# A change to a kernel

A Trainium2 kernel in Tile for eight cores. Each change is traced through the code before it is run; then its result is given, and at the end why.

## The inputs

From the reference program:

~~~python
D_MODEL = 1024
BATCH = 1
SEQ = 512
DEPTH = 1
HEAD_DIM = 64
ROT_DIM = HEAD_DIM // 4
ROPE_THETA = 500000.0
BLOCK = 128
A_Q_HEADS = 16
A_KV_HEADS = 4
A_WINDOW = 128
B_GROUPS = ((128, 1), (512, 4), (2048, 16))
B_NG = len(B_GROUPS)
B_HEADS_PER_GROUP = 4
B_HEADS = B_NG * B_HEADS_PER_GROUP
A_Q_W = A_Q_HEADS * HEAD_DIM
A_KV_W = A_KV_HEADS * HEAD_DIM
B_W = B_HEADS * HEAD_DIM
SPLITS = (A_Q_W, A_Q_W + A_KV_W, A_Q_W + 2 * A_KV_W, A_Q_W + 2 * A_KV_W + B_W, A_Q_W + 2 * A_KV_W + 2 * B_W)
IN_W = A_Q_W + 2 * A_KV_W + 3 * B_W
A_OUT_W = A_Q_W
B_OUT_W = B_HEADS_PER_GROUP * HEAD_DIM
N_BRANCH = 2
D_FF = ((8 * D_MODEL // 3 + 255) // 256) * 256
DN_ALPHA = (2 * DEPTH) ** 0.25
DN_BETA = (8 * DEPTH) ** -0.25
LN_EPS = 1e-5
NEG = -1e30
kernel_name = "hybrid_gated_window_dilated_encoder_layer"
_drawn_inputs = setup_float32
def setup_float32(seed: int = 0) -> dict:
    key = jax.random.key(0)
    ks = jax.random.split(key, 16)
    f32 = jnp.float32
    n = lambda k, shape, sc: jax.random.normal(k, shape, f32) * sc
    x = jax.random.normal(ks[0], (BATCH, SEQ, D_MODEL), f32)
    w_in = n(ks[1], (DEPTH, D_MODEL, IN_W), D_MODEL ** -0.5)
    col_scale = np.ones((IN_W,), np.float32)
    col_scale[SPLITS[1]:SPLITS[2]] = DN_BETA
    col_scale[SPLITS[4]:] = DN_BETA
    w_in = w_in * jnp.asarray(col_scale)
    a_sink = n(ks[2], (DEPTH, A_Q_HEADS), 0.5)
    w_gate = n(ks[3], (DEPTH, D_MODEL, N_BRANCH * D_MODEL), D_MODEL ** -0.5)
    b_gate = n(ks[4], (DEPTH, N_BRANCH * D_MODEL), 0.1)
    w_br_a = n(ks[5], (DEPTH, A_OUT_W, D_MODEL), A_OUT_W ** -0.5)
    w_br_b = n(ks[6], (DEPTH, B_OUT_W, D_MODEL), B_OUT_W ** -0.5)
    w_out = n(ks[7], (DEPTH, D_MODEL, D_MODEL), DN_BETA * D_MODEL ** -0.5)
    ln1_g = 1.0 + n(ks[8], (DEPTH, D_MODEL), 0.02)
    ln1_b = n(ks[9], (DEPTH, D_MODEL), 0.02)
    w_ff_gate = n(ks[10], (DEPTH, D_MODEL, D_FF), D_MODEL ** -0.5)
    w_ff_up = n(ks[11], (DEPTH, D_MODEL, D_FF), D_MODEL ** -0.5)
    w_ff_down = n(ks[12], (DEPTH, D_FF, D_MODEL), DN_BETA * D_FF ** -0.5)
    ln2_g = 1.0 + n(ks[13], (DEPTH, D_MODEL), 0.02)
    ln2_b = n(ks[14], (DEPTH, D_MODEL), 0.02)
    return {"x": x, "w_in": w_in, "a_sink": a_sink, "w_gate": w_gate, "b_gate": b_gate,
            "w_br_a": w_br_a, "w_br_b": w_br_b, "w_out": w_out, "ln1_g": ln1_g, "ln1_b": ln1_b,
            "w_ff_gate": w_ff_gate, "w_ff_up": w_ff_up, "w_ff_down": w_ff_down,
            "ln2_g": ln2_g, "ln2_b": ln2_b}
def setup_float32(seed=0):
    import zlib
    import numpy as np
    out = dict(_drawn_inputs(seed))
    spreads = {}
    factors = {'a_sink': 28.054,
     'w_gate': 5.626,
     'b_gate': 33.163,
     'w_br_a': 2.975,
     'w_br_b': 3.147,
     'ln1_g': 2.879,
     'ln1_b': 2.736,
     'ln2_g': 7.546,
     'ln2_b': 7.888}
    for name, (base, spread) in spreads.items():
        noise = np.random.default_rng([zlib.crc32(name.encode()), seed]).standard_normal(out[name].shape)
        drawn = base * np.exp(spread * noise) if base else spread * noise
        out[name] = __import__('jax').numpy.asarray(drawn.astype(out[name].dtype))
    for name, factor in factors.items():
        out[name] = (out[name] * factor).astype(out[name].dtype)
    return out
def setup_inputs():
    return {k: jnp.asarray(v).astype(jnp.bfloat16) for k, v in setup_float32(0).items()}
~~~

## The kernel

This version passes the check below. Parts that the changes do not touch are left out, as marked.

~~~python
import numpy as np
import ml_dtypes
import concourse.bass as bass
from concourse import mybir
BF = mybir.dt.bfloat16
F32 = mybir.dt.float32
AF = mybir.ActivationFunctionType
OP = mybir.AluOpType
AX = mybir.AxisListType
ALL = ("core_a", "core_b", "hbm")
GROUPS = [list(range(8))]
S, D = 512, 1024
ALPHA = 2.0 ** 0.25
EPS = 1e-5
NEG = -1e30
HC = ((0, 128), (256, 96), (128, 128))
ET = mybir.EngineType
ORDER = (
    "PQ RQ P1 RaQ TQ R1 P0 EQb Ra1 EQ Rc1 T1 P2 R0 Ea1 Ra0 Rc0 T0 Qa1 R2 Ea0 Ra2 Rc2 SA01 T2 Qa0 MA01 Ea2 XA01 "
    "SA10 NA01 Q0 MA10 DA01 XA10 ZA01 SA00 R4 VA01 Q1 NA10 Rc4 Ra4 DA10 MA00 ZA10 XA00 R5 T4 SA11 VA10 Ra5 g01 "
    "Rc5 E4 NA00 MA11 T5 n01 P3 DA00 E5 k01 XA11 SB0 R3 NA11 Rc3 Ra3 ZA00 DA11 T3 MB0 g00 VA00 Ea3 XB0 SA21 O0 "
    "MA21 ZA11 n00 SA20 NB0 XA21 k00 W0 SA30 MA20 g10 DB0 Gg0 NA21 VA11 XA20 DA21 NA20 Z0B0 MA30 n10 O1 DA20 "
    "V0B0 k10 Z1B0 SB1 W1 V1B0 XA30 ZA20 NA30 MB1 OB0 VA20 ZA21 SA31 WB0 VA21 g11 G0 DA30 XB1 MA31 gq0 O2 XA31 "
    "ZA30 NB1 YA0 n11 W2 DB1 TS k11 VA30 NA31 oB0 Gg1 DA31 Z1B1 Z0B1 t10 YB0 V1B1 V0B1 ZA31 OB1 t20 VA31 MX0 "
    "WB1 O3 m00 W3 WO0 G1 gq1 oB1 YA1 r_0 q_0 PM0 YB1 c10 t11 sq0 u_0 t21 ho0 MX1 hf0 HT0 m01 e00 WO1 Gb0 Ga0 "
    "r_1 FE00 q_1 PM1 FO00 c11 sq1 u_1 FO01 sl00 hf1 hm00 ho1 FO02 sl01 hm01 HT1 sl02 e01 hm02 Ga1 Gb1 "
)
ON_ACT = {"DA01", "DA11", "DB0", "E5", "W1", "W3", "WB0", "WB1", "m01"}
EA_DVE = {"Ea0", "Ea1"}
EV_DVE = {("A10", 0), ("A11", 0), ("A30", 0), ("B0", 1), ("B1", 1)}
def input_shard_spec():
    return {
        "w_gate": (None, None, ALL),
        "b_gate": (None, ALL),
        "w_ff_gate": (None, None, ALL),
        "w_ff_up": (None, None, ALL),
        "w_ff_down": (None, ALL, None),
    }
def _tables():
    bf = ml_dtypes.bfloat16
    half = 8
    inv = 500000.0 ** (-np.arange(half, dtype=np.float32) / half)
# ... lines 43 to 69 left out
def kernel(tc, ins, outs):
# ... lines 71 to 81 left out
    with tc.tile_pool(name="sb", bufs=1) as sb, tc.tile_pool(name="wk", bufs=4) as wk, \
# ... lines 83 to 85 left out
        cst = sb.tile([128, 384], BF, name="cst")
        ident = cst[:, 0:128]
        nc.sync.dma_start(out=ident, in_=d_cst[:, 0:128])
        xs = [sb.tile([128, 1024], BF, name=f"xs{i}") for i in range(4)]
        for i in range(4):
            nc.sync.dma_start(out=xs[i][:], in_=x[i * 128:(i + 1) * 128, :])
        wa = sb.tile([128, 8, 384], BF, name="wa")
        wo = sb.tile([128, 8, 448], BF, name="wo")
# ... lines 94 to 100 left out
        wg = sb.tile([128, 8, 256], BF, name="wg")
        nc.sync.dma_start(out=wg[:], in_=ins["w_gate"][0].rearrange("(j p) c -> p j c", p=128))
        bg = sb.tile([128, 256], BF, name="bg")
        nc.gpsimd.memset(bg[:], 0.0)
        nc.sync.dma_start(out=bg[0:1], in_=ins["b_gate"][:, :])
        mb = sb.tile([128, 2, 640], BF, name="mb")
        nc.sync.dma_start(out=mb[:], in_=d_mb[bass.ds(pid_s % 2, 1)].rearrange("o p (n c) -> p (o n) c", n=2))
        rn = sb.tile([128, 4, 32], F32, name="rn")
        nc.gpsimd.dma_start(out=rn[:], in_=d_rn[:, :].rearrange("p (n c) -> p n c", n=4))
        nc.gpsimd.dma_start(out=cst[:, 128:384], in_=d_cst[:, 128:384])
        ro = sb.tile([128, 2, 32], F32, name="ro")
        par_g = pid_g % 2
        nc.gpsimd.dma_start(out=ro[:], in_=d_ro[bass.ds(par_g, 1)].rearrange("o p (n c) -> p (o n) c", n=2))
        sink = sb.tile([128, 2], BF, name="sink")
        nc.gpsimd.dma_start(
            out=sink[:], in_=ins["a_sink"][0:1, bass.ds(pid_g * 2, 2)].broadcast_to([128, 2]))
        pair = sb.tile([128, 128], F32, name="pair")
        xr = sb.tile([128, 2, 256], BF, name="xr")
        lnp = {nm: sb.tile([128, 256], BF, name=nm) for nm in ("ln1_g", "ln1_b", "ln2_g", "ln2_b")}
        def load_rows():
            for p in range(2):
                nc.sync.dma_start(out=xr[:, p, :],
                                  in_=x[bass.ds(pid_s * 32 + 256 * p, 32), :].rearrange("t (c f) -> c t f", c=4))
            nc.sync.dma_start(out=pair[:], in_=d_pair[:, :])
            for nm, t in lnp.items():
                nc.sync.dma_start(out=t[:],
                                  in_=ins[nm][0:1, :].rearrange("o (c f) -> c o f", c=4).broadcast_to([4, 32, 256]))
        wbb = sb.tile([128, 4, 1024], BF, name="wbb")
        wba = [sb.tile([128, 4, 1024], BF, name=f"wba{i}") for i in range(2)]
# ... lines 130 to 132 left out
        warm = sb.tile([128, 512], BF, name="warm")
        nc.vector.memset(warm[:], 0.0)
        epst = sb.tile([128, 2], F32, name="epst")
        nc.vector.memset(epst[:, 0:1], 0.0)
        nc.vector.memset(epst[:, 1:2], EPS)
        mhalf = sb.tile([128, 1], F32, name="mhalf")
        nc.vector.memset(mhalf[:], -0.5)
        ones = sb.tile([128, 128], BF, name="ones")
        nc.vector.memset(ones[:], 0.0)
        nc.vector.memset(ones[0:1], 1.0)
        xT = sb.tile([128, 8, 512], BF, name="xT")
        stn = sb.tile([128, 4, 256], BF, name="stn")
        sto = sb.tile([128, 2, 512], BF, name="sto")
        vp = sb.tile([128, 4, 320], BF, name="vp")
        vpB = sb.tile([128, 2, 2, 128], BF, name="vpB")
# ... lines 148 to 151 left out
        qaT = sb.tile([128, 2, 512], BF, name="qaT")
        kT = sb.tile([128, 512], BF, name="kT")
        qb0T = sb.tile([128, 2, 128], BF, name="qb0T")
        qbT = sb.tile([128, 2, 2, 2, 128], BF, name="qbT")
        nc.vector.memset(qaT[64:128], 0.0)
        nc.gpsimd.memset(qbT[:], 0.0)
        kbT = sb.tile([128, 2, 128], BF, name="kbT")
        oo = [sb.tile([128, 8, 48], BF, name=f"oo{p}") for p in range(2)]
        rec = [sb.tile([128, 8, 48], BF, name=f"rec{p}") for p in range(2)]
        oBn = [sb.tile([128, 4, 32], BF, name=f"oBn{p}") for p in range(2)]
        gsb = sb.tile([128, 2, 2, 256], BF, name="gsb")
        gtmp = [sb.tile([32, 8, 256], BF, name=f"gtmp{p}") for p in range(2)]
        gq = sb.tile([128, 2, 2, 256], BF, name="gq")
        with tc.tile_pool(name="ps", bufs=2, space=bass.MemoryType.PSUM) as pp:
            NB = {"pj": 2, "S": 3, "PT": 2, "PO": 1}
            def bank(nm="pj", dt=F32, n=512):
                return pp.tile([128, 2048 // (4 if dt == F32 else 2)], dt, name=nm, bufs=NB[nm])
            def keep_warm(n, tag="PO"):
                ps = bank(tag)
                for _ in range(n):
                    nc.tensor.matmul(ps[:], lhsT=warm[:, 0:128], rhs=warm[:], start=True, stop=True)
            keep_warm(8)
            for i in range(4):
                pt = bank(("S", "PT", "S", "PT")[i], dt=BF)
                for k in range(8):
                    nc.tensor.transpose(pt[:, k * 128:(k + 1) * 128], xs[i][:, k * 128:(k + 1) * 128], ident)
                src = pt[:].rearrange("p (k t) -> p k t", k=8)
                dst = xT[:, :, i * 128:(i + 1) * 128]
                nc.vector.tensor_copy(dst[:, 0:4], src[:, 0:4])
                nc.scalar.copy(dst[:, 4:8], src[:, 4:8])
            gps, gth = {}, {}
            dum = wk.tile([128, 2], F32, name="dum")
            def op_g(p, q):
                ps = gps[p, q] = bank("PT")
                lw = xT[:, :, p * 256:(p + 1) * 256].rearrange("p k (m q) -> p k q m", q=2)
                for k in range(8):
                    nc.tensor.matmul(ps[:, 0:256], lhsT=lw[:, k, q], rhs=wg[:, k, :], start=(k == 0), stop=False)
                nc.tensor.matmul(ps[:, 0:256], lhsT=ones[:, :], rhs=bg[:, :], start=False, stop=True)
            def op_n(p, q):
                gth[p, q] = wk.tile([128, 256], F32, name="th", bufs=2)
                nc.scalar.activation(gth[p, q][:], gps[p, q][:, 0:256], AF.Tanh, scale=0.5)
            def op_k(p, q):
                nc.gpsimd.tensor_scalar(gsb[:, p, q], gth[p, q][:], 0.5, 0.5, op0=OP.mult, op1=OP.add)
            def send_g(p):
                with tc.collective(replica_groups=GROUPS, shared_outs=[gtmp[p][:]], sems=1, stream=f"g{p}") as cc:
                    inc = cc.remote_dma_broadcast_einops(gtmp[p][:], gsb[:, p], remote_sem=cc.sems[0],
                                                         rearrange="R (S a) q f -> S (a q) R f")
                    cc.wait_inc(cc.sems[0], inc, acquire=[gtmp[p][:]])
            def op_gq(p):
                for cq in range(4):
                    nc.vector.tensor_copy(gq[cq * 32:cq * 32 + 32, p],
                                          gtmp[p][:].rearrange("t (b c) f -> t c b f", b=2)[:, cq])
            rot = {}
            def rope(n, ps, nseg, tab):
                seg = ps[:, 0:nseg * 64].rearrange("p (s d) -> p s d", d=64)
                ta, tb = rot[n] = [wk.tile([128, 5, 16], F32, name=nm) for nm in ("ta", "tb")]
                bc = lambda a, b: tab[:, a:b].unsqueeze(1).broadcast_to([128, nseg, b - a])
                nc.vector.tensor_tensor(ta[:, 0:nseg], seg[:, :, 0:16], bc(0, 16), op=OP.mult)
                nc.vector.tensor_tensor(tb[:, 0:nseg, 0:8], seg[:, :, 8:16], bc(16, 24), op=OP.mult)
                nc.vector.tensor_tensor(tb[:, 0:nseg, 8:16], seg[:, :, 0:8], bc(24, 32), op=OP.mult)
            def op_Rc(n):
                ta, tb = rot[n]
                for sl, dv in nat_dests(n) if n < 4 else own_dests(n - 4):
                    nc.vector.tensor_tensor(dv[:, :, 0:16], ta[:, sl], tb[:, sl], op=OP.add)
            def rope_tail(ps, nseg, dests):
                seg = ps[:, 0:nseg * 64].rearrange("p (s d) -> p s d", d=64)
                for sl, dv in dests:
                    nc.scalar.copy(dv[:, :, 16:64], seg[:, sl, 16:64])
            wout = [sb.tile([128, 2, 1024], BF, name=f"wout{i}") for i in range(4)]
            def load_wout(i):
                nc.sync.dma_start(out=wout[i][:], in_=ins["w_out"][0][i * 256:(i + 1) * 256].rearrange("(j p) c -> p j c", p=128))
# ... lines 223 to 225 left out
            wgu = sb.tile([128, 8, 736], BF, name="wgu")
            wfd = sb.tile([128, 3, 1024], BF, name="wfd")
            def load_ff(p):
                if p == 0:
                    nc.gpsimd.tensor_copy(wout[3][0:1, 0, 0:2], oo[0][0:1, 7, 46:48])
                    load_wout(3)
                    load_rows()
                elif p == 1:
                    nc.gpsimd.tensor_copy(wgu[0:1, 0, 0:2], oo[1][0:1, 7, 46:48])
                    nc.sync.dma_start(out=wgu[:, :, 0:352], in_=ins["w_ff_gate"][0].rearrange("(j p) c -> p j c", p=128))
                    nc.sync.dma_start(out=wgu[:, :, 384:736], in_=ins["w_ff_up"][0].rearrange("(j p) c -> p j c", p=128))
                else:
                    nc.scalar.copy(wfd[0:1, 0, 0:2], rows[1].st[0:1, 0:2])
                    for hc, (o, m) in enumerate(HC):
                        nc.sync.dma_start(out=wfd[0:m, hc, :], in_=ins["w_ff_down"][0][o:o + m])
            pj, tr = {}, {}
            TR = "PO"
            def nat_dests(n):
                return [(slice(0, 2), stn[:, n, 128:256].rearrange("p (h d) -> p h d", d=64))]
            def own_dests(e):
                sv = sto[:, e].rearrange("p (s d) -> p s d", d=64)
                return [(slice(0, 2), sv[:, 1:3]), (slice(2, 5), sv[:, 5:8])]
            def op_PQ():
                ps = pj["q"] = bank()
                for n in range(4):
                    for k in range(8):
                        nc.tensor.matmul(ps[:, n * 128:n * 128 + 128], lhsT=xT[:, k, n * 128:(n + 1) * 128],
                                         rhs=wa[:, k, 0:128], start=(k == 0), stop=(k == 7), skip_group_check=True)
            def op_RQ():
                seg = pj["q"][:].rearrange("p (n s d) -> p n s d", n=4, d=64)
                ta = wk.tile([128, 4, 2, 16], F32, name="taq", bufs=1)
                tb = wk.tile([128, 4, 2, 16], F32, name="tbq", bufs=1)
                bc = lambda a, b: rn[:, :, a:b].unsqueeze(2).broadcast_to([128, 4, 2, b - a])
                nc.vector.tensor_tensor(ta[:], seg[:, :, :, 0:16], bc(0, 16), op=OP.mult)
                nc.vector.tensor_tensor(tb[:, :, :, 0:8], seg[:, :, :, 8:16], bc(16, 24), op=OP.mult)
                nc.vector.tensor_tensor(tb[:, :, :, 8:16], seg[:, :, :, 0:8], bc(24, 32), op=OP.mult)
                dq = stn[:, :, 0:128].rearrange("p n (s d) -> p n s d", d=64)
                nc.vector.tensor_tensor(dq[:, :, :, 0:16], ta[:], tb[:], op=OP.add)
            def op_RaQ():
                nc.scalar.copy(stn[:, :, 0:128].rearrange("p n (s d) -> p n s d", d=64)[:, :, :, 16:64],
                               pj["q"][:].rearrange("p (n s d) -> p n s d", n=4, d=64)[:, :, :, 16:64])
            def op_TQ():
                pt = tr["q"] = bank(TR, dt=BF)
                for n in range(4):
                    nc.tensor.transpose(pt[:, n * 128:(n + 1) * 128], stn[:, n, 0:128], ident)
            def op_EQ(h):
                cp(False, qaT[0:64, h], tr["q"][h * 64:h * 64 + 64, 0:512], 0.125)
            def op_P(n):
                ps = pj[n] = bank()
                for k in range(8):
                    nc.tensor.matmul(ps[:, 0:256], lhsT=xT[:, k, n * 128:(n + 1) * 128], rhs=wa[:, k, 128:384],
                                     start=(k == 0), stop=(k == 7))
            def op_R(n):
                if n < 4:
                    rope(n, pj[n], 2, rn[:, n])
                else:
                    rope(n, pj[n], 5, ro[:, n - 4])
            def op_Ra(n):
                if n < 4:
                    rope_tail(pj[n], 2, nat_dests(n))
                    nc.scalar.copy(vp[:, n, 64:320].rearrange("p (s d) -> p s d", d=128)[:, :, 0:64],
                                   pj[n][:, 128:256].rearrange("p (s d) -> p s d", d=64))
                else:
                    rope_tail(pj[n], 5, own_dests(n - 4))
                    nc.scalar.copy(vpB[:, n - 4, :, 0:64], pj[n][:, 320:448].rearrange("p (g d) -> p g d", d=64))
            def op_T(n):
                pt = tr[n] = bank(TR, dt=BF)
                if n < 4:
                    nc.tensor.transpose(pt[:, 0:128], stn[:, n, 128:256], ident)
                else:
                    for m in range(4):
                        nc.tensor.transpose(pt[:, m * 128:(m + 1) * 128], sto[:, n - 4, m * 128:(m + 1) * 128], ident)
            def op_E(n):
                act = f"E{n}" in ON_ACT
                e = n - 4
                for h in range(3):
                    dst = qb0T if h == 0 else qbT[:, h - 1, :, e]
                    cp(act, dst[:, :, e * 64:e * 64 + 64],
                       tr[n][:, h * 128:(h + 1) * 128].rearrange("p (q t) -> p q t", q=2), 0.125)
                cp(act, kbT[:, e], tr[n][:, 384:512])
            def op_Ea(n):
                cp(f"Ea{n}" not in EA_DVE, kT[:, n * 128:(n + 1) * 128], tr[n][:, 0:128])
            par = pid_p % 2
            xo = xT[:].rearrange("q k (v e p) -> q k p e v", e=2, p=2)
            def op_Qa(e):
                pj[4 + e] = bank()
                own_mm(e, 0, 192)
            def op_Q(e):
                own_mm(e, 192, 448)
            def own_mm(e, a, b):
                for k in range(8):
                    nc.tensor.matmul(pj[4 + e][:, a:b], rhs=wo[:, k, a:b], start=(k == 0), stop=(k == 7),
                                     lhsT=xo[:, k, bass.ds(par, 1), e, :].rearrange("q o v -> q (o v)"),
                                     skip_group_check=True)
            class Chain:
                t = None
                def __init__(self):
                    self.pt = {}
            def mk_a(b, h):
                c = Chain()
                lo, hi = max(b - 1, 0), min(b + 1, 3)
                c.nb, c.lo, c.b, c.h = hi - lo + 1, lo, b, h
                c.w = c.nb * 128
                c.kind, c.name = "A", f"A{b}{h}"
                def s():
                    ps = bank("S")
                    w = c.w
                    c.ps = [(ps, w + 1)]
                    nc.tensor.matmul(ps[:, 0:w], lhsT=qaT[:, h, b * 128:(b + 1) * 128],
                                     rhs=kT[:, lo * 128:(hi + 1) * 128], start=True, stop=False, skip_group_check=True)
                    if lo < b:
                        nc.tensor.matmul(ps[:, 0:128], lhsT=ident, rhs=cst[:, 128:256], start=False, stop=False,
                                         skip_group_check=True)
                    if hi > b:
                        nc.tensor.matmul(ps[:, w - 128:w], lhsT=ident, rhs=cst[:, 256:384], start=False, stop=False,
                                         skip_group_check=True)
                    nc.tensor.matmul(ps[:, w:w + 1], lhsT=ident, rhs=sink[:, h:h + 1], start=False, stop=True,
                                     skip_group_check=True)
                c.s = s
                return c
            def mk_b(p):
                c = Chain()
                c.p_, c.nb, c.kind, c.name = p, 5, "B", f"B{p}"
                def s():
                    p0, p1 = bank("S"), bank("S")
                    nc.tensor.matmul(p0[:, 0:384], lhsT=qb0T[:, p], rhs=kT[:, p * 128:p * 128 + 384], start=True,
                                     stop=False)
                    nc.tensor.matmul(p0[:, 0:384], lhsT=ident, rhs=mb[:, p, 0:384], start=False, stop=True)
                    nc.tensor.matmul(p1[:, 0:256], lhsT=ident, rhs=mb[:, p, 384:640], start=True, stop=False,
                                     skip_group_check=True)
                    for g in range(2):
                        for e in range(2):
                            nc.tensor.matmul(p1[:, g * 128:g * 128 + 128], lhsT=qbT[:, g, p, e], rhs=kbT[:, e],
                                             start=False, stop=(g == 1 and e == 1), skip_group_check=True)
                    c.ps = [(p0, 384), (p1, 256)]
                c.s = s
                return c
            def st_max(c):
                c.mx = wk.tile([128, 8], F32, name="mx", bufs=6)
                for i, (ps, w) in enumerate(c.ps):
                    nc.vector.tensor_reduce(c.mx[:, i:i + 1], ps[:, 0:w], axis=AX.X, op=OP.max, negate=True)
                if len(c.ps) == 2:
                    nc.vector.tensor_tensor(c.mx[:, 0:1], c.mx[:, 0:1], c.mx[:, 1:2], op=OP.min)
            def st_exp(c):
                c.p = wk.tile([128, 640], BF, name="pexp", bufs=4)
                o = 0
                for i, (ps, w) in enumerate(c.ps):
                    nc.scalar.activation(c.p[:, o:o + w], ps[:, 0:w], AF.Exp, bias=c.mx[:, 0:1],
                                         accum_out=c.mx[:, 2 + i:3 + i])
                    o += w
            def st_rec(c):
                if len(c.ps) == 2:
                    nc.vector.tensor_tensor(c.mx[:, 2:3], c.mx[:, 2:3], c.mx[:, 3:4], op=OP.add)
                nc.vector.reciprocal(c.mx[:, 4:5], c.mx[:, 2:3])
            def st_dg(c):
                c.dg = wk.tile([128, 128], BF, name="dg")
                cp("D" + c.name in ON_ACT, c.dg[:], ident, c.mx[:, 4:5])
            def st_pt(c, g):
                n = c.nb if c.kind == "A" else 3 - g
                pt = c.pt[g] = bank("PT")
                for m in range(n):
                    nc.tensor.matmul(pt[:, m * 128:(m + 1) * 128], lhsT=c.p[:, (3 * g + m) * 128:(3 * g + m + 1) * 128],
                                     rhs=c.dg[:], start=True, stop=True)
            def st_ev(c, g):
                if c.t is None:
                    c.t = wk.tile([128, 5, 128], BF, name="ptT", bufs=4)
                n = c.nb if c.kind == "A" else 3 - g
                sv = c.pt[g][:, 0:n * 128].rearrange("p (m q) -> p m q", q=128)
                if (c.name, g) in EV_DVE:
                    nc.vector.tensor_copy(c.t[:, 3 * g:3 * g + n], sv)
                else:
                    nc.scalar.copy(c.t[:, 3 * g:3 * g + n], sv)
            def st_pv(c, prev):
                po = c.po = bank("PO")
                if c.kind == "A":
                    for d in (prev, c):
                        for m in range(d.nb):
                            nc.tensor.matmul(po[:, 0:128], lhsT=vp[:, d.lo + m, 64 - 64 * d.h:192 - 64 * d.h],
                                             rhs=d.t[:, m], start=(d.h == 0 and m == 0),
                                             stop=(d.h == 1 and m == d.nb - 1))
                else:
                    for m in range(3):
                        nc.tensor.matmul(po[:, 0:128], lhsT=vp[:, c.p_ + m, 192:320], rhs=c.t[:, m], start=(m == 0),
                                         stop=False, skip_group_check=True)
                    for g in range(2):
                        for e in range(2):
                            nc.tensor.matmul(po[:, e * 64:e * 64 + 64], lhsT=vpB[:, e, g],
                                             rhs=c.t[:, 3 + g, e * 64:e * 64 + 64], start=False, stop=(g == 1),
                                             skip_group_check=True)
            def cp(act, out, in_, scale=None):
                if act:
                    nc.scalar.activation(out, in_, AF.Copy, scale=1.0 if scale is None else scale)
                elif scale is None:
                    nc.vector.tensor_copy(out, in_)
                else:
                    nc.vector.tensor_scalar(out, in_, scale, None, op0=OP.mult)
            def st_oe(c, act):
                if c.kind == "A":
                    p, g = c.b // 2, c.b % 2
                    cp(act, oo[p][:, g * 4:g * 4 + 4, 0:32], c.po[:, 0:128].rearrange("p (s t) -> p s t", t=32))
                else:
                    cp(act, oo[c.p_][:, :, 32:48].rearrange("d s (v e) -> d s e v", e=2),
                       c.po[:, 0:128].rearrange("d (e s v) -> d s e v", e=2, s=8))
            def send_o(p):
                with tc.collective(replica_groups=GROUPS, shared_outs=[rec[p][:]], sems=1, stream=f"o{p}") as cc:
                    inc = cc.remote_dma_broadcast_einops(rec[p][:], oo[p][:], remote_sem=cc.sems[0],
                                                         rearrange="R p S t -> S p R t")
                    cc.wait_inc(cc.sems[0], inc, acquire=[rec[p][:]])
            hmine = [[sb.tile([128, 4, 32], BF, name=f"hmine{p}{h}") for h in range(2)] for p in range(2)]
            hall = [[sb.tile([128, 8, 4, 32], BF, name=f"hall{p}{h}") for h in range(2)] for p in range(2)]
            h1f = sb.tile([128, 2, 256], F32, name="h1f")
            class Row:
                pass
            def rn_r(c, res, y):
                c.st = wk.tile([128, 8], F32, name="st")
                c.r = wk.tile([128, 256], F32, name="lnr", bufs=2)
                nc.vector.scalar_tensor_tensor(c.r[:], res, ALPHA, y, op0=OP.mult, op1=OP.add, accum_out=c.st[:, 0:1])
            def rn_sq(c):
                sq = wk.tile([128, 256], F32, name="lnsq", bufs=2)
                nc.scalar.activation(sq[:], c.r[:], AF.Square, accum_out=c.st[:, 1:2])
            def rn_pm(c, pm):
                c.pm = pm
                parts = [c.st, c.st2] if hasattr(c, "st2") else [c.st]
                for i, st in enumerate(parts):
                    nc.tensor.matmul(pm[:, 0:2], lhsT=pair[:], rhs=st[:, 0:2], start=(i == 0),
                                     stop=(i == len(parts) - 1))
            def rn_c1(c):
                nc.vector.tensor_tensor(c.st[:, 2:4], c.pm[:, 0:2], epst[:], op=OP.add)
                nc.vector.scalar_tensor_tensor(c.st[:, 4:5], c.st[:, 2:3], c.st[:, 2:3], c.st[:, 3:4], op0=OP.mult,
                                               op1=OP.subtract, reverse1=True)
            def rn_rstd(c):
                nc.gpsimd.tensor_tensor(c.st[:, 6:7], c.st[:, 4:5], mhalf[:], op=OP.pow)
            def rn_u(c, g):
                c.u = wk.tile([128, 256], F32, name="lnu", bufs=2)
                nc.vector.scalar_tensor_tensor(c.u[:], c.r[:], c.st[:, 2:3], g[:], op0=OP.subtract, op1=OP.mult)
            def rn_sum(c, res, y):
                rn_r(c, res, y)
                rn_sq(c)
            def rn_stat(c, pm, g):
                rn_pm(c, pm)
                rn_c1(c)
                rn_rstd(c)
                rn_u(c, g)
            def rn_out(c, b, o):
                nc.vector.scalar_tensor_tensor(o, c.u[:], c.st[:, 6:7], b[:], op0=OP.mult, op1=OP.add)
            rows = [Row(), Row()]
            def op_oB(p, c):
                nc.vector.tensor_copy(oBn[p][:].rearrange("d j (i q) -> d j i q", q=2),
                                      rec[p][:, :, 32:48].rearrange("d (j q) i -> d j i q", q=2))
            def op_YA(p, c):
                c.ya = bank()
                for k in range(8):
                    for cq in range(4):
                        nc.tensor.matmul(c.ya[cq * 32:cq * 32 + 32, 0:256], lhsT=rec[p][:, k, 0:32],
                                         rhs=wba[k // 4][:, k % 4, cq * 256:(cq + 1) * 256],
                                         start=(k == 0), stop=(k == 7), tile_position=(0, cq * 32))
            def op_YB(p, c):
                c.yb = bank()
                for k in range(4):
                    for cq in range(4):
                        nc.tensor.matmul(c.yb[cq * 32:cq * 32 + 32, 0:256], lhsT=oBn[p][:, k, :],
                                         rhs=wbb[:, k, cq * 256:(cq + 1) * 256], start=(k == 0), stop=(k == 3),
                                         tile_position=(0, cq * 32))
            def op_t1(p, c):
                c.t1 = wk.tile([128, 256], BF, name="t1", bufs=2)
                nc.vector.tensor_tensor(c.t1[:], gq[:, p, 0], c.ya[:, 0:256], op=OP.mult)
            def op_t2(p, c):
                c.t2 = wk.tile([128, 256], BF, name="t2", bufs=2)
                nc.vector.tensor_tensor(c.t2[:], gq[:, p, 1], c.yb[:, 0:256], op=OP.mult)
            def op_MX(p, c):
                c.mx = bank("PT")
                c.mT = wk.tile([128, 2, 4, 32], BF, name="mT", bufs=2)
                for t, s0, s1 in ((c.t1, True, False), (c.t2, False, True)):
                    for h in range(2):
                        nc.tensor.matmul(c.mx[:, h * 128:(h + 1) * 128], lhsT=t[:, h * 128:(h + 1) * 128], rhs=ident,
                                         start=s0 and h == 0, stop=s1, skip_group_check=True)
            def op_m0(p, c):
                cp(f"m0{p}" in ON_ACT, c.mT[:], c.mx[:, 0:256].rearrange("p (k h t) -> p k h t", k=2, h=4))
            def op_WO(p, c):
                c.py = bank("S")
                for k in range(8):
                    for cq in range(4):
                        nc.tensor.matmul(c.py[cq * 32:cq * 32 + 32, 0:256], lhsT=c.mT[:, k % 2, k // 2, :],
                                         rhs=wout[k // 2][:, k % 2, cq * 256:(cq + 1) * 256],
                                         start=(k == 0), stop=(k == 7), tile_position=(0, cq * 32))
            def op_r_(p, c):
                rn_r(c, xr[:, p], c.py[:, 0:256])
            def op_q_(p, c):
                rn_sq(c)
                if p == 1:
                    nc.scalar.copy(wgu[:, :, 352:384], wgu[:, :, 704:736])
                    load_ff(2)
            def op_PM(p, c):
                rn_pm(c, bank("S"))
            def op_c1(p, c):
                rn_c1(c)
            def op_sq(p, c):
                rn_rstd(c)
            def op_u_(p, c):
                rn_u(c, lnp["ln1_g"])
            def op_ho(p, c):
                c.h1b = wk.tile([128, 256], BF, name="h1b", bufs=2)
                rn_out(c, lnp["ln1_b"], c.h1b[:])
            def op_HT(p, c):
                c.ht = bank("S", dt=BF)
                for h in range(2):
                    nc.tensor.transpose(c.ht[:, h * 128:(h + 1) * 128], c.h1b[:, h * 128:(h + 1) * 128], ident)
            def op_e0(p, c):
                for h in range(2):
                    nc.vector.tensor_copy(hmine[p][h][:], c.ht[:, h * 128:h * 128 + 128].rearrange("p (k t) -> p k t", k=4))
# ... lines 536 to 538 left out
            def send_h(p, h):
                with tc.collective(replica_groups=GROUPS, shared_outs=[hall[p][h][:]], sems=1, stream=f"h{p}{h}") as cc:
                    inc = cc.remote_dma_broadcast_einops(hall[p][h][:], hmine[p][h][:], remote_sem=cc.sems[0],
                                                         repeat="R p c t -> S p R c t")
                    cc.wait_inc(cc.sems[0], inc, acquire=[hall[p][h][:]])
            hid = [sb.tile([128, 3, 256], BF, name=f"hid{p}") for p in range(2)]
            pf = [sb.tile([128, 2, 1024], BF, name=f"pf{p}") for p in range(2)]
            rs = [sb.tile([128, 8, 256], BF, name=f"rs{p}") for p in range(2)]
            ot = [sb.tile([128, 256], BF, name=f"ot{p}") for p in range(2)]
            oall = [[sb.tile([128, 8, 256], BF, name=f"oall{p}{i}") for i in range(2)] for p in range(2)]
            acc, sgt = {}, {}
            def ff1_mm(p, hc, hs):
                o, m = HC[hc]
                if hs[0] == 0:
                    acc[p, hc] = (bank("S"), bank())
                for i, ps in enumerate(acc[p, hc]):
                    for h in hs:
                        for k in range(4):
                            flags = dict(start=(h == 0 and k == 0), stop=(h == 1 and k == 3))
                            if i == 0 or m == 128:
                                f = o + 384 * i
                                nc.tensor.matmul(ps[:, 0:256], lhsT=wgu[:, 2 * k + h, f:f + 128],
                                                 rhs=hall[p][h][:, :, k, :], **flags)
                            else:
                                for t in range(2):
                                    nc.tensor.matmul(ps[t * 64:t * 64 + 64, 0:128], lhsT=wgu[:, 2 * k + h, 640:704],
                                                     rhs=hall[p][h][:, 4 * t:4 * t + 4, k, :],
                                                     tile_position=(0, t * 64), **flags)
            def ff1_sl(p, hc):
                m = HC[hc][1]
                sgt[p, hc] = wk.tile([128, 256], BF, name="sg", bufs=2)
                nc.scalar.activation(sgt[p, hc][0:m], acc[p, hc][0][0:m, 0:256], AF.Silu)
            def ff1_hm(p, hc):
                sg, (x_, y) = sgt[p, hc], acc[p, hc]
                if HC[hc][1] == 128:
                    nc.vector.tensor_tensor(hid[p][:, hc], sg[:], y[:, 0:256], op=OP.mult)
                    return
                for t in range(2):
                    nc.vector.tensor_tensor(hid[p][0:64, hc, t * 128:t * 128 + 128], sg[0:64, t * 128:t * 128 + 128],
                                            y[t * 64:t * 64 + 64, 0:128], op=OP.mult)
                nc.vector.tensor_tensor(hid[p][64:96, hc], sg[64:96], x_[96:128, 0:256], op=OP.mult)
            def ff1(p, hc):
                ff1_mm(p, hc, (0, 1))
                ff1_sl(p, hc)
                ff1_hm(p, hc)
            def ff2(p, nh):
                pss = [bank(("PT", "S")[nh]) for _ in range(2)]
                for hc, (o, m) in enumerate(HC):
                    lw = hid[p][0:m, hc].rearrange("p (m q) -> p q m", q=2)
                    for q in range(2):
                        nc.tensor.matmul(pss[q][:], lhsT=lw[:, q], rhs=wfd[0:m, hc, nh * 512:(nh + 1) * 512],
                                         start=(hc == 0), stop=(hc == 2))
                nc.vector.tensor_copy(pf[p][:, 0, nh * 512:(nh + 1) * 512], pss[0][:])
                nc.scalar.copy(pf[p][:, 1, nh * 512:(nh + 1) * 512], pss[1][:])
            def ff2q(p, cq, tag):
                for q in range(2):
                    ps = bank(tag)
                    for hc, (o, m) in enumerate(HC):
                        lw = hid[p][0:m, hc].rearrange("p (m q) -> p q m", q=2)
                        nc.tensor.matmul(ps[:, 0:256], lhsT=lw[:, q], rhs=wfd[0:m, hc, cq * 256:(cq + 1) * 256],
                                         start=(hc == 0), stop=(hc == 2))
                    (nc.vector.tensor_copy, nc.scalar.copy)[q](pf[p][:, q, cq * 256:(cq + 1) * 256], ps[:, 0:256])
            def send_f(p):
                with tc.collective(replica_groups=GROUPS, shared_outs=[rs[p][:]], sems=1, stream=f"r{p}") as cc:
                    inc = 0
                    for cq in range(4):
                        inc += cc.remote_dma_broadcast_einops(
                            rs[p][cq * 32:cq * 32 + 32], pf[p][:, :, cq * 256:(cq + 1) * 256], remote_sem=cc.sems[0],
                            rearrange="R (S a) q f -> S (a q) R f")
                    cc.wait_inc(cc.sems[0], inc, acquire=[rs[p][:]])
            def ln2_sum(p):
                c = rows2[p]
                c.st = wk.tile([128, 8], F32, name="st")
                c.st2 = wk.tile([128, 2], F32, name="st2")
                c.r = wk.tile([128, 256], F32, name="lnr", bufs=2)
                sq = wk.tile([128, 256], F32, name="lnsq", bufs=2)
                for h, st in enumerate((c.st, c.st2)):
                    hv = slice(h * 128, h * 128 + 128)
                    ps = bank(("S", "pj")[h])
                    for r_ in range(8):
                        nc.tensor.matmul(ps[:, 0:128], lhsT=ident, rhs=rs[p][:, r_, hv], start=(r_ == 0),
                                         stop=(r_ == 7))
                    nc.vector.scalar_tensor_tensor(c.r[:, hv], h1f[:, p, hv], ALPHA, ps[:, 0:128], op0=OP.mult,
                                                   op1=OP.add, accum_out=st[:, 0:1])
                    nc.scalar.activation(sq[:, hv], c.r[:, hv], AF.Square, accum_out=st[:, 1:2])
            rows2 = [Row(), Row()]
            ysum = sb.tile([128, 256], F32, name="ysum")
            def ln2_part(p, a, b):
                nc.vector.tensor_reduce(ysum[:, a:b], rs[p][:, :, a:b].rearrange("p r c -> p c r"), axis=AX.X, op=OP.add)
            def ln2_out(p, c):
                rn_out(c, lnp["ln2_b"], ot[p][:])
                for i in range(2):
                    hv = slice(i * 64, i * 64 + 64)
                    with tc.collective(replica_groups=GROUPS, shared_outs=[oall[p][i][hv]], sems=1,
                                       stream=f"f{p}{i}") as cc:
                        inc = cc.remote_dma_broadcast_einops(oall[p][i][hv], ot[p][hv], remote_sem=cc.sems[0],
                                                             repeat="R p f -> S p R f")
                        cc.wait_inc(cc.sems[0], inc, acquire=[oall[p][i][hv]])
            def store(p):
                for cq in range(4):
                    eng = nc.sync if cq % 2 == 0 or p == 0 else nc.scalar
                    eng.dma_start(
                        out=out[256 * p:256 * p + 256, cq * 256:(cq + 1) * 256].rearrange("(r l) f -> l r f", r=8),
                        in_=oall[p][cq // 2][cq * 32:cq * 32 + 32])
            ch = {c.name: c for c in [mk_a(b, h) for b in range(4) for h in range(2)] + [mk_b(e) for e in range(2)]}
            for o in ORDER.split():
                if o[:2] in F3:
                    p = int(o[2])
                    F3[o[:2]](p, rows[p])
                elif o[:2] in ("FE", "FO"):
                    p, hc = int(o[2]), int(o[3])
                    ff1_mm(p, hc, (0,) if o[1] == "E" else (1,) if hc == 0 else (0, 1))
                elif o[:2] == "sl":
                    ff1_sl(int(o[2]), int(o[3]))
                elif o[:2] == "hm":
                    ff1_hm(int(o[2]), int(o[3]))
                elif o[:2] == "hf":
                    rn_out(rows[int(o[2])], lnp["ln1_b"], h1f[:, int(o[2])])
                elif o[:2] in ("Ga", "Gb"):
                    send_h(int(o[2]), "ab".index(o[1]))
                elif o[:2] == "Gg":
                    send_g(int(o[2]))
                elif o[:2] == "gq":
                    op_gq(int(o[2]))
                elif o[0] in "gnk":
                    {"g": op_g, "n": op_n, "k": op_k}[o[0]](int(o[1]), int(o[2]))
                elif o[0] == "G":
                    send_o(int(o[1]))
                    load_ff(int(o[1]))
                elif o[:2] == "EQ":
                    op_EQ(len(o) - 2)
                elif o[-1] == "Q":
                    {"PQ": op_PQ, "RQ": op_RQ, "RaQ": op_RaQ, "TQ": op_TQ}[o]()
                elif o == "TS":
                    nc.scalar.activation(dum[:], epst[:], AF.Silu)
                elif o[0] == "K":
                    keep_warm(int(o[2:]), "pj" if o[1] == "j" else "PO")
                elif o[1:] in ch and o[0] != "O" and o[0] != "W":
                    c = ch[o[1:]]
                    {"S": lambda c: c.s(), "M": st_max, "X": st_exp, "N": st_rec, "D": st_dg,
                     "Z": lambda c: st_pt(c, 0), "V": lambda c: st_ev(c, 0)}[o[0]](c)
                elif o[0] in "ZV":
                    (st_pt if o[0] == "Z" else st_ev)(ch[o[2:]], int(o[1]))
                elif o[0] in "OW":
                    c = ch[o[1:]] if o[1] == "B" else ch[f"A{o[1]}1"]
                    if o[0] == "O":
                        st_pv(c, None if c.kind == "B" else ch[f"A{o[1]}0"])
                    else:
                        st_oe(c, o in ON_ACT)
                else:
                    n = int(o[-1])
                    {"P": op_P, "Q": op_Q, "Qa": op_Qa, "R": op_R, "Rc": op_Rc, "Ra": op_Ra, "T": op_T, "E": op_E, "Ea": op_Ea}[o[:-1]](n)
            c0, c1 = rows2
            ff2(0, 0)
            ff2(0, 1)
            send_f(0)
            ff1(1, 0)
            ln2_part(0, 0, 128)
            ff1(1, 1)
            ln2_part(0, 128, 256)
            ff1(1, 2)
            rn_sum(c0, h1f[:, 0], ysum[:])
            ff2(1, 0)
            rn_pm(c0, bank("PO"))
            rn_c1(c0)
            rn_rstd(c0)
            ff2q(1, 2, "S")
            rn_u(c0, lnp["ln2_g"])
            ff2q(1, 3, "pj")
            send_f(1)
            ln2_out(0, c0)
            keep_warm(4)
            ln2_sum(1)
            rn_stat(c1, bank("PO"), lnp["ln2_g"])
            ln2_out(1, c1)
            store(0)
            store(1)
~~~

## The check

Each version is built for the chip and then run in the instruction-level simulator with its race detector on. The run must end, and the outputs must be finite and agree with the reference within bounds. A version can fail by a data race, a semaphore race, a deadlock, NaN or inf, wrong values, a read of memory that it has not written, or a refusal by the build. The simulator fills memory that was never written with NaN and refuses most reads of bytes that still belong to an earlier tile. Tile gives a tile its slot at its first write; tiles of one tag take their slots in the order in which the code first writes them, while other ready work may be reordered; a deadlock over slots is found when the kernel is built. The race detector takes semaphore waits and drains, with what follows from them, as order. Queue order serves between TensorE's matmuls and transposes, except in the row-tile case below; on another engine it does not order a compute instruction's write after an earlier compute instruction's read, whatever the distance. It also counts as data races, when nothing orders them, two engines on one PSUM bank and 32-partition quadrant, reads included; two matmuls from different row tiles of one tiling mode into one bank and quadrant; and two Pool instructions in which different Q7 cores both read or both write the same 16 partitions, the cores being counted from each operand's start partition. A wait on an engine's compute instruction covers its earlier compute instructions. Most reads of SBUF or PSUM bytes last written under another tensor's name are refused, padding included.

## Change 1, to the kernel above

~~~diff
--- before.py
+++ after.py
@@ -16,18 +16,19 @@
 HC = ((0, 128), (256, 96), (128, 128))
 ET = mybir.EngineType
 ORDER = (
-    "PQ RQ P1 RaQ TQ R1 P0 EQb Ra1 EQ Rc1 T1 P2 R0 Ea1 Ra0 Rc0 T0 Qa1 R2 Ea0 Ra2 Rc2 SA01 T2 Qa0 MA01 Ea2 XA01 "
-    "SA10 NA01 Q0 MA10 DA01 XA10 ZA01 SA00 R4 VA01 Q1 NA10 Rc4 Ra4 DA10 MA00 ZA10 XA00 R5 T4 SA11 VA10 Ra5 g01 "
-    "Rc5 E4 NA00 MA11 T5 n01 P3 DA00 E5 k01 XA11 SB0 R3 NA11 Rc3 Ra3 ZA00 DA11 T3 MB0 g00 VA00 Ea3 XB0 SA21 O0 "
-    "MA21 ZA11 n00 SA20 NB0 XA21 k00 W0 SA30 MA20 g10 DB0 Gg0 NA21 VA11 XA20 DA21 NA20 Z0B0 MA30 n10 O1 DA20 "
-    "V0B0 k10 Z1B0 SB1 W1 V1B0 XA30 ZA20 NA30 MB1 OB0 VA20 ZA21 SA31 WB0 VA21 g11 G0 DA30 XB1 MA31 gq0 O2 XA31 "
-    "ZA30 NB1 YA0 n11 W2 DB1 TS k11 VA30 NA31 oB0 Gg1 DA31 Z1B1 Z0B1 t10 YB0 V1B1 V0B1 ZA31 OB1 t20 VA31 MX0 "
-    "WB1 O3 m00 W3 WO0 G1 gq1 oB1 YA1 r_0 q_0 PM0 YB1 c10 t11 sq0 u_0 t21 ho0 MX1 hf0 HT0 m01 e00 WO1 Gb0 Ga0 "
-    "r_1 FE00 q_1 PM1 FO00 c11 sq1 u_1 FO01 sl00 hf1 hm00 ho1 FO02 sl01 hm01 HT1 sl02 e01 hm02 Ga1 Gb1 "
+    "PQ RQ P0 RaQ U0 TQ R0 P1 EQ Ra0 U1 EQb Rc0 P2 R1 T0 Rc1 Ra1 U2 Ea0 T1 Qa1 R2 Ea1 Ra2 Rc2 SA01 T2 Qa0 MA01 "
+    "Ea2 XA01 SA11 NA01 Q1 MA11 DA01 XA11 ZA01 SA10 R5 VA01 Q0 NA11 MA10 Ra5 DA11 XA10 Rc5 ZA11 R4 T5 VA11 "
+    "SA00 NA10 E5 P3 DA10 Ra4 Rc4 ZA10 U3 MA00 VA10 T4 XA00 R3 g01 E4 NA00 Rc3 DA00 j01 Ra3 SB0 n01 SC0 k01 "
+    "MB0 O1 MC0 ZA00 g00 W1 VA00 XB0 T3 j00 Ea3 O0 n00 SB1 NB0 W0 k00 SC1 DB0 MB1 Z1B0 Gg0 Z0B0 V1B0 SA21 MC1 "
+    "V0B0 g11 MA21 XB1 OB0 j11 WB0 NB1 SA20 XA21 G0 SA31 DB1 g10 MA20 n11 k11 gq0 Z1B1 XA20 j10 V1B1 YA0 NA21 "
+    "oB0 n10 MA31 DA21 k10 NA20 XA31 DA20 Gg1 Z0B1 NA31 t10 YB0 DA31 V0B1 ZA31 SA30 t20 VA31 OB1 MA30 MX0 WB1 "
+    "ZA20 XA30 m00 VA20 NA30 WO0 DA30 TS gq1 ZA30 ZA21 r_0 VA30 VA21 q_0 O3 PM0 W3 c10 O2 sq0 u_0 W2 G1 ho0 "
+    "hf0 HT0 e00 YA1 oB1 Gb0 Ga0 YB1 t11 FE00 t21 MX1 FO00 m01 WO1 sl00 hm00 FO01 r_1 q_1 PM1 FO02 sl01 c11 "
+    "hm01 sq1 u_1 ho1 hf1 sl02 HT1 e01 hm02 Ga1 Gb1 "
 )
-ON_ACT = {"DA01", "DA11", "DB0", "E5", "W1", "W3", "WB0", "WB1", "m01"}
-EA_DVE = {"Ea0", "Ea1"}
-EV_DVE = {("A10", 0), ("A11", 0), ("A30", 0), ("B0", 1), ("B1", 1)}
+ON_ACT = {"DA10", "DA21", "DA31", "E4", "W0", "W1", "W2", "W3", "WB0"}
+EA_DVE = {"Ea0", "Ea1", "Ea3"}
+EV_DVE = {("A00", 0), ("A21", 0)}
 def input_shard_spec():
     return {
         "w_gate": (None, None, ALL),
@@ -181,12 +182,18 @@
                 nc.scalar.copy(dst[:, 4:8], src[:, 4:8])
             gps, gth = {}, {}
             dum = wk.tile([128, 2], F32, name="dum")
+            def gate_mm(p, q, ks):
+                lw = xT[:, :, p * 256:(p + 1) * 256].rearrange("p k (m q) -> p k q m", q=2)
+                for k in ks:
+                    nc.tensor.matmul(gps[p, q][:, 0:256], lhsT=lw[:, k, q], rhs=wg[:, k, :], start=(k == 0), stop=False,
+                                     skip_group_check=True)
             def op_g(p, q):
-                ps = gps[p, q] = bank("PT")
-                lw = xT[:, :, p * 256:(p + 1) * 256].rearrange("p k (m q) -> p k q m", q=2)
-                for k in range(8):
-                    nc.tensor.matmul(ps[:, 0:256], lhsT=lw[:, k, q], rhs=wg[:, k, :], start=(k == 0), stop=False)
-                nc.tensor.matmul(ps[:, 0:256], lhsT=ones[:, :], rhs=bg[:, :], start=False, stop=True)
+                gps[p, q] = bank("PT")
+                gate_mm(p, q, range(4))
+            def op_j(p, q):
+                gate_mm(p, q, range(4, 8))
+                nc.tensor.matmul(gps[p, q][:, 0:256], lhsT=ones[:, :], rhs=bg[:, :], start=False, stop=True,
+                                 skip_group_check=True)
             def op_n(p, q):
                 gth[p, q] = wk.tile([128, 256], F32, name="th", bufs=2)
                 nc.scalar.activation(gth[p, q][:], gps[p, q][:, 0:256], AF.Tanh, scale=0.5)
@@ -271,10 +278,14 @@
             def op_EQ(h):
                 cp(False, qaT[0:64, h], tr["q"][h * 64:h * 64 + 64, 0:512], 0.125)
             def op_P(n):
-                ps = pj[n] = bank()
-                for k in range(8):
-                    nc.tensor.matmul(ps[:, 0:256], lhsT=xT[:, k, n * 128:(n + 1) * 128], rhs=wa[:, k, 128:384],
-                                     start=(k == 0), stop=(k == 7))
+                pj[n] = bank()
+                nat_mm(n, range(4))
+            def op_U(n):
+                nat_mm(n, range(4, 8))
+            def nat_mm(n, ks):
+                for k in ks:
+                    nc.tensor.matmul(pj[n][:, 0:256], lhsT=xT[:, k, n * 128:(n + 1) * 128], rhs=wa[:, k, 128:384],
+                                     start=(k == 0), stop=(k == 7), skip_group_check=True)
             def op_R(n):
                 if n < 4:
                     rope(n, pj[n], 2, rn[:, n])
@@ -347,25 +358,31 @@
                 c = Chain()
                 c.p_, c.nb, c.kind, c.name = p, 5, "B", f"B{p}"
                 def s():
-                    p0, p1 = bank("S"), bank("S")
+                    p0 = bank("S")
+                    c.ps = [(p0, 384)]
                     nc.tensor.matmul(p0[:, 0:384], lhsT=qb0T[:, p], rhs=kT[:, p * 128:p * 128 + 384], start=True,
                                      stop=False)
                     nc.tensor.matmul(p0[:, 0:384], lhsT=ident, rhs=mb[:, p, 0:384], start=False, stop=True)
+                def s2():
+                    p1 = bank("S")
                     nc.tensor.matmul(p1[:, 0:256], lhsT=ident, rhs=mb[:, p, 384:640], start=True, stop=False,
                                      skip_group_check=True)
                     for g in range(2):
                         for e in range(2):
                             nc.tensor.matmul(p1[:, g * 128:g * 128 + 128], lhsT=qbT[:, g, p, e], rhs=kbT[:, e],
                                              start=False, stop=(g == 1 and e == 1), skip_group_check=True)
-                    c.ps = [(p0, 384), (p1, 256)]
-                c.s = s
+                    c.ps.append((p1, 256))
+                c.s, c.s2 = s, s2
                 return c
             def st_max(c):
                 c.mx = wk.tile([128, 8], F32, name="mx", bufs=6)
-                for i, (ps, w) in enumerate(c.ps):
-                    nc.vector.tensor_reduce(c.mx[:, i:i + 1], ps[:, 0:w], axis=AX.X, op=OP.max, negate=True)
-                if len(c.ps) == 2:
-                    nc.vector.tensor_tensor(c.mx[:, 0:1], c.mx[:, 0:1], c.mx[:, 1:2], op=OP.min)
+                part_max(c, 0)
+            def part_max(c, i):
+                ps, w = c.ps[i]
+                nc.vector.tensor_reduce(c.mx[:, i:i + 1], ps[:, 0:w], axis=AX.X, op=OP.max, negate=True)
+            def st_max2(c):
+                part_max(c, 1)
+                nc.vector.tensor_tensor(c.mx[:, 0:1], c.mx[:, 0:1], c.mx[:, 1:2], op=OP.min)
             def st_exp(c):
                 c.p = wk.tile([128, 640], BF, name="pexp", bufs=4)
                 o = 0
@@ -660,8 +677,11 @@
                     send_g(int(o[2]))
                 elif o[:2] == "gq":
                     op_gq(int(o[2]))
-                elif o[0] in "gnk":
-                    {"g": op_g, "n": op_n, "k": op_k}[o[0]](int(o[1]), int(o[2]))
+                elif o[:2] in ("SC", "MC"):
+                    c = ch["B" + o[2]]
+                    c.s2() if o[0] == "S" else st_max2(c)
+                elif o[0] in "gjnk":
+                    {"g": op_g, "j": op_j, "n": op_n, "k": op_k}[o[0]](int(o[1]), int(o[2]))
                 elif o[0] == "G":
                     send_o(int(o[1]))
                     load_ff(int(o[1]))
@@ -687,7 +707,7 @@
                         st_oe(c, o in ON_ACT)
                 else:
                     n = int(o[-1])
-                    {"P": op_P, "Q": op_Q, "Qa": op_Qa, "R": op_R, "Rc": op_Rc, "Ra": op_Ra, "T": op_T, "E": op_E, "Ea": op_Ea}[o[:-1]](n)
+                    {"P": op_P, "U": op_U, "Q": op_Q, "Qa": op_Qa, "R": op_R, "Rc": op_Rc, "Ra": op_Ra, "T": op_T, "E": op_E, "Ea": op_Ea}[o[:-1]](n)
             c0, c1 = rows2
             ff2(0, 0)
             ff2(0, 1)
~~~

### Trace

1. Hunks in order.
 - ORDER is rewritten: new tokens U0–U3, j.., SC., MC.; every pool tag's first-write order changes. ON_ACT, EA_DVE and EV_DVE swap engines for some copies.
 - `op_g` splits into `op_g` (k 0..3) and `op_j` (k 4..7 plus the bias row), one bank of tag PT.
 - `op_P` splits into `op_P` and `op_U` in one pj bank.
 - `mk_b` splits `s` into `s` and `s2`; p1 (tag S) is first written in `s2`.
 - `st_max` splits off `st_max2`, both on `c.mx`.
 - The dispatcher gets SC/MC, j and U.

2. Dispatch. `elif o[:2] in ("SC", "MC")` stands before the chain branch, so "SC0" gives `ch["B0"]`. "U0" falls to the last dict, and "j01" to the gjnk branch. Does any new token meet an earlier branch? "SC0" is no chain name at `o[1:]`, and "U0" is not in ZV or OW. Every token lands where intended.

3. Split accumulation groups. g01 issues k=0 with `start=(k == 0)`, and j01 follows after E4, NA00, Rc3 and DA00. Could another matmul start in that bank and clear its written-bits? The bank belongs to the live PT tile until n01 reads it. The Trainium skill's PSUM page limits the clear to the bank and quadrants that the starting matmul writes. P0/U0 likewise share one pj bank with no other writer. R0 comes after U0, R1 after U1, R2 after U2 and R3 after U3; n01, n00, n11 and n10 each follow their j.

4. B chains. SC0 appends (p1, 256) to `c.ps`; MB0 makes mx column 0 and MC0 writes column 1 and then the min. XB0 follows MC0, and XB1 follows MC1. `len(c.ps) == 2` in `st_rec` holds at NB0 and NB1. MB0 comes after SC0, but `part_max(c, 0)` reads only part 0. E4 and E5 precede SB0, so qb0T and kbT are filled for both e.

5. Tag S, three slots x, y, z: SA01 x, SA11 y, SA10 z, SA00 x (XA01 earlier), SB0 y (XA11), SC0 z (XA10), SB1 x (XA00), SC1 y (XB0), SA21 z (XB0), SA20 x (XB1), SA31 y (XB1), SA30 z (XA21), WO0 x (XA20), PM0 y (XA31), HT0 z (XA30), FE00 x (r_0), WO1 y (c10), FO01 z (e00), PM1 x (hm00), FO02 y (r_1), HT1 x (c11). Each releasing read is written earlier in ORDER, so no slot cycle forms here.

6. Tag PT, two slots: ZA01 a, ZA11 b, ZA10 a (VA01), g01 b (VA11), ZA00 a (VA10), g00 b (n01), Z1B0 a (VA00), Z0B0 b (n00), g11 a (V1B0), g10 b (V0B0), Z1B1 a (n11), Z0B1 a (V1B1), ZA31 b (n10), MX0 a (V0B1), ZA20 b (VA31), ZA30 a (m00), ZA21 b (VA20), MX1 a (VA30). All releases come earlier.

7. Tags pj and PO. pj: q, 0, 1, 2, 5, 4, 3, YA0, YB0, YA1, YB1, FE00, FO01, FO02. P3 reuses the bank of pj[5] after R5 and Ra5; YA0 that of pj[4] after Ra4; FE00 that of YA1 after t11; FO01 that of YB1 after t21; FO02 that of FE00 after hm00. PO has one bank: TQ, T0, T1, T2, T5, T4, O1, T3, O0, OB0, OB1, O3, O2; the evacuations EQb, Ea0, Ea1, Ea2, E5, E4, W1, Ea3, W0, WB0, WB1 and W3 precede each successor.

8. ptT with four slots: V1B0 takes A10's slot, read last by O1, which is earlier; V1B1 takes A11's (O1); VA30 takes B0's (OB0); VA21 takes B1's (OB1). pexp: XA30 needs B1's last reader, Z0B1, also earlier. The build has no reason for a slot deadlock.

9. Attention operands. SA11 reads kT blocks 0..2, written by Ea0, Ea1 and Ea2. SB1 reads kT[128:512] after Ea3. OB1 reads vp block 3 after Ra3. G0 comes after W0, W1 and WB0; G1 after W2, W3 and WB1. All written first.

10. The tail of ORDER moves the feed-forward tokens: "sl00 hm00 FO01 r_1 q_1 PM1 FO02". What does FO01 read? p=0, hc=1, hs=(0, 1), with `HC[1] = (256, 96)`, so o=256 and m=96. For i=0, f=256 and `lhsT=wgu[:, 2 * k + h, f:f + 128]` is columns 256..383 of wgu. Columns 352..383 lie past the gate weights.

11. Who writes wgu columns 352..383? `load_ff(1)` at G1 fills `wgu[:, :, 0:352]` and `wgu[:, :, 384:736]`; its small `tensor_copy` touches columns 0:2. The one printed writer is `nc.scalar.copy(wgu[:, :, 352:384], wgu[:, :, 704:736])` in `op_q_` under `if p == 1`, thus token q_1. The old order has "FE00 q_1 PM1 FO00 c11 sq1 u_1 FO01", with the copy first. The new one has FO01 two tokens before q_1.

12. Can the scheduler put the copy first anyway? Dependencies follow the code order: FO01's matmul becomes an earlier reader and the copy waits behind it as a write after a read. FO01 therefore reads 32 columns for each of eight j slices that nothing has written, on every schedule and on every core.

13. Do those columns matter? They yield output partitions 96..127 of the S bank, used by `sg[64:96], x_[96:128, 0:256]` in `hm01` as the up half of hid[64:96]. The first bad matmul is h=0, k=0, and NaN would then flow through hid into ff2 and the output. Could an unseen line set the columns? wgu is created after left-out lines 223 to 225; lines 536 to 538 lie between `op_e0` and `send_h`, and their content is not printed.

14. Remaining places. FO00 and FE00 at hc=0 read columns 0:128 and 384:512, loaded at G1. FO02 reads 128:256 and 512:640, loaded. The wfd load in q_1 still precedes ff2.

15. Weighing: slots, groups and the B split close. One fault remains, certain on every schedule: FO01 reads wgu[:, :, 352:384] ahead of its only printed writer. The expected first failure is a read of never-written memory; the NaN further down is its consequence.

Verdict before the run: it reads memory that it has not written, or goes out of bounds (chance of passing: 3 in 100).

### Result

The version read memory that it had not written, or went out of bounds.

~~~text
concourse.bass_interp.WorkerFailure: Worker process crashed during simulation: 1 (exit code 1), 2 (exit code 1), 3 (exit code 1), 4 (exit code 1), 5 (exit code 1), 6 (exit code 1), 7 (exit code 1), 8 (exit code 1)
Worker 1 raised RuntimeError: Attempt to read data for sbuf tensor wgu_258 (id: 57) accessed memory that's partially uninitialized
(The other workers' errors are in this exception's `raised`, and on stderr.)
~~~

## Trying a fix

Steps 10 to 12 hold: the partially uninitialized tensor wgu_258 is `wgu`, and FO01 reads its columns 352 to 383 before q_1 copies them. Step 14 clears the other feed-forward reads. Moving `r_1 q_1` ahead of FO01 supplies the write; PM1 stays put, keeping tag S's order.

~~~diff
--- before.py
+++ after.py
@@ -24,5 +24,5 @@
     "oB0 n10 MA31 DA21 k10 NA20 XA31 DA20 Gg1 Z0B1 NA31 t10 YB0 DA31 V0B1 ZA31 SA30 t20 VA31 OB1 MA30 MX0 WB1 "
     "ZA20 XA30 m00 VA20 NA30 WO0 DA30 TS gq1 ZA30 ZA21 r_0 VA30 VA21 q_0 O3 PM0 W3 c10 O2 sq0 u_0 W2 G1 ho0 "
-    "hf0 HT0 e00 YA1 oB1 Gb0 Ga0 YB1 t11 FE00 t21 MX1 FO00 m01 WO1 sl00 hm00 FO01 r_1 q_1 PM1 FO02 sl01 c11 "
+    "hf0 HT0 e00 YA1 oB1 Gb0 Ga0 YB1 t11 FE00 t21 MX1 FO00 m01 WO1 sl00 hm00 r_1 q_1 FO01 PM1 FO02 sl01 c11 "
     "hm01 sq1 u_1 ho1 hf1 sl02 HT1 e01 hm02 Ga1 Gb1 "
 )
~~~

The copy now precedes FO01 in code order and follows G1, so its source is loaded and FO01 waits for it. r_1 needs only WO1, which stays earlier. The first writes of tags S and pj keep their order, and lnr, lnsq and st gain no tile, so no slot cycle appears. The remaining risk is a later fault that the crash hid, or something in the left-out lines; the walk over the other tags shows none. Chance of passing: 88 in 100.

The patched version passed the check.

The run confirms that moving `r_1 q_1` ahead of FO01 cures the fault in the simulator; the patched version was not run on a chip. It gives up the change's placement of FO01 before those two tokens and leaves the copy tied to q_1. The forecast's "r_1 needs only WO1" is false: `rn_r(c, xr[:, p], c.py[:, 0:256])` also needs `xr`, which G0 loads earlier. Another place to mend is the dispatcher's FE branch, which could issue the copy after FE00 instead of `op_q_`.

## Why change 1 failed

Tile takes dependencies in code order: a write placed after a read waits for that read and cannot supply its data. Before the change, q_1 stood before FO01, and that alone protected the read.

The rule comes from the code and the message. A chip would be harmed: the stale columns give output partitions 96..127, which `ff1_hm` multiplies into `hid[p][64:96, hc]` and on to the output (not run on a chip).

The trace in hindsight. The forecast before the run was right, and steps 10 to 12 decided it. Two of its details are false and harmless. Step 1's "every pool tag's first-write order changes" is too broad: the tags `t1`, `t2` and `sg` are first written in the same order as before. The other is step 5's "PM1 x (hm00)". With hc = 0, `ff1_hm` returns after using `y`, the pj bank; the S bank's last reader is sl00, which is also earlier. The pj and PO counts in step 7 recount correctly. Step 13 left lines 536 to 538 open; the result shows that nothing there wrote all those columns before the read. The patched version passes with the changed ORDER except for the place of `r_1 q_1`, which supports the trace's closing of slots, split groups and the B-chain split in the simulator.

To carry over. When an order list of tokens is rewritten, check what each token does on the side: a copy hidden inside one token, such as q_1's fill of a weight gap, must still come before every token that reads the filled columns.
